# A change to a kernel

A Trainium2 kernel in Tile. Each change is traced through the code before it is run; then its result is given, and at the end why.

## The inputs

From the reference program:

~~~python
D_MODEL = 1024
BATCH = 1
SEQ = 512
DEPTH = 1
CHUNK = 64
QBLK = 128
N_MIXERS = 4
N_MEM = 256
ATT_HEADS = 16
ATT_HD = D_MODEL // ATT_HEADS
ML_HEADS = 4
ML_DK = D_MODEL // 2 // ML_HEADS
ML_DV = D_MODEL // ML_HEADS
GLA_HEADS = 4
GLA_DK = D_MODEL // 2 // GLA_HEADS
GLA_DV = D_MODEL // GLA_HEADS
GLA_RANK = 16
GLA_TAU = 16.0
XA_HEADS = 4
XA_HD = D_MODEL // XA_HEADS
D_FF = 2816
CONV_W = 3
DN_ALPHA = (2.0 * DEPTH) ** 0.25
DN_BETA = (8.0 * DEPTH) ** -0.25
LN_EPS = 1e-5
RMS_EPS = 1e-6
FOX_F_BIAS = 2.0
ML_F_BIAS = 3.0
SB_IN = 3 * D_MODEL
FOX_IN = 3 * D_MODEL + ATT_HEADS
ML_WIDTHS = [ML_HEADS * ML_DK, ML_HEADS * ML_DK, ML_HEADS * ML_DV, ML_HEADS * ML_DV, ML_HEADS, ML_HEADS]
GLA_WIDTHS = [GLA_HEADS * GLA_DK, GLA_HEADS * GLA_DK, GLA_HEADS * GLA_DV, GLA_HEADS * GLA_DV, GLA_RANK]
F32 = jnp.float32
DEPTH_2 = 2
N_A = DEPTH_2 // 2
N_B = DEPTH_2 - N_A
EPS = 1e-6
D_FF_2 = ((8 * D_MODEL + 3 * 256 - 1) // (3 * 256)) * 256
SSM_EXPAND = 2
CONV_W_2 = 4
def setup_inputs(seed=0):
    out = dict(first_inputs(seed))
    for name, value in second_inputs(seed + 1).items():
        if name != "x":
            out[name + "_2"] = value
    return out
def setup_inputs(seed=0):
    import zlib
    import numpy as np
    out = dict(_drawn_inputs(seed))
    spreads = {}
    factors = {'ffn_conv_b': 3.667, 'cmp_pos_k_2': 7.18}
    for name, (base, spread) in spreads.items():
        noise = np.random.default_rng([zlib.crc32(name.encode()), seed]).standard_normal(out[name].shape)
        drawn = base * np.exp(spread * noise) if base else spread * noise
        out[name] = __import__('jax').numpy.asarray(drawn.astype(out[name].dtype))
    for name, factor in factors.items():
        out[name] = (out[name] * factor).astype(out[name].dtype)
    return out
~~~

## The kernel

This version passes the check below. Parts that the changes do not touch are left out, as marked.

~~~python
import math
from contextlib import ExitStack
import numpy as np
import concourse.bass as bass
import concourse.tile as tile
from concourse import mybir
from concourse.masks import make_identity
from concourse._compat import with_exitstack
F32 = mybir.dt.float32
FR = mybir.dt.float32r
BF = mybir.dt.bfloat16
AF = mybir.ActivationFunctionType
ALU = mybir.AluOpType
AX = mybir.AxisListType
P = 128
T = 512
D = 1024
NT = 4
NK = 8
ALPHA = 2.0 ** 0.25
LN_EPS = 1e-5
# ... lines 22 to 27 stand in the diff
NFF = 22
MOD_ORDER = (0, 1, 2, 3, 4, 5, 12, 13, 6, 7, 8, 9, 10, 11)
COLS = {}
def _col_layout():
    at = 0
    for name, n in (("ln_g", 24), ("ln_b", 24), ("ffn_conv", 132), ("ffn_conv_b", 44),
                    ("npre_mix", 16), ("npre_ffn", 16), ("npost_mix", 16), ("npost_ffn", 16),
                    ("kv_norm", 8), ("mod_b", 96), ("kv_mod_b", 16),
# ... lines 36 to 39 left out
NCOLS = _col_layout()
class Stream:
    def __init__(self, nc, pool, plan, raw_bufs, hl_bufs, ahead):
        self.nc, self.pool, self.plan = nc, pool, plan
        self.rb, self.hb, self.ahead = raw_bufs, hl_bufs, ahead
        self.at = 0
        self.n_dma = 0
        self.n_split = 0
# ... lines 48 to 53 stand in the diff
        t = self.pool.tile([P, 1024], F32, name=f"raw{i}", tag="raw", bufs=NRAW)
        self.nc.sync.dma_start(t[:, :w], ap)
        self.raw[i] = t
    def _split(self, i):
        w = self.plan[i][2]
        t = self.raw.pop(i)
        if i in self.apart:
            h, l = [[self.apart[i]() for _ in range(2)] for _ in range(2)]
            for k in range(2):
                sl = slice(k * 512, (k + 1) * 512)
                self.nc.scalar.copy(h[k], t[:, sl])
                self.nc.vector.tensor_sub(l[k], t[:, sl], h[k].bitcast(F32))
            self.hl[i] = (h, l)
            return
        h, l = self.hl[i] = self._pair(i)
# ... lines 69 to 74 stand in the diff
    def split_part(self, i, k):
        if k == 0:
            self.hl[i] = self._pair(i)
        h, l = self.hl[i]
        sl = slice(k * 512, (k + 1) * 512)
        self.nc.scalar.copy(h[:, sl], self.raw[i][:, sl])
        self.nc.vector.tensor_sub(l[:, sl], self.raw[i][:, sl], h[:, sl].bitcast(F32))
    def fill(self, upto):
        upto = min(upto, len(self.plan) - 1)
# ... lines 84 to 89 left out
    def group(self, names, aheads):
        at = self.at
        return [self.take(n, a, at) for n, a in zip(names, aheads)]
    def take(self, name, ahead=None, oldest=None):
        i = self.at
        assert self.plan[i][0] == name, (self.plan[i][0], name)
        self.fill(i + (self.ahead if ahead is None else ahead))
        self.at += 1
        oldest = i if oldest is None else oldest
        while self.n_dma < min(self.n_split + self.rb, len(self.plan)):
            self._dma(self.n_dma)
            self.n_dma += 1
        if self.hook and i == oldest:
            self.hook(i)
        return self.hl.pop(i)
def run_gens(*gens):
    live = [[g, float(next(g)), 0.0] for g in gens]
    stuck = set()
    while live:
# ... lines 109 to 113 left out
        except StopIteration:
            live.remove(e)
            stuck.clear()
            continue
        if c is None:
            stuck.add(id(e))
        else:
            e[2] += c
            stuck.clear()
def rev(ap, lo, hi):
    a = ap[:, hi - 1:hi]
    return bass.AP(tensor=a.tensor, offset=a.offset, ap=[list(a.ap[0]), [-1, hi - lo]])
@with_exitstack
def kernel_body(ctx: ExitStack, tc: tile.TileContext, ins, out, dbg=None):
    nc = tc.nc
    dbg = dbg or {}
    mm = nc.tensor.matmul
    V, S, G = nc.vector, nc.scalar, nc.gpsimd
    cp = ctx.enter_context(tc.tile_pool(name="cp", bufs=1))
    wp = ctx.enter_context(tc.tile_pool(name="wp", bufs=1))
    bp = ctx.enter_context(tc.tile_pool(name="bp", bufs=1))
# ... lines 135 to 139 left out
    def nm(s):
        uid[0] += 1
        return f"{s}_{uid[0]}"
    def gt(shape=(P, 1024), dt=F32, name="g"):
        return bp.tile(list(shape), dt, name=nm(name), tag="g", bufs=NG)
    def st(shape=(P, 512), dt=F32, name="s"):
        return bp.tile(list(shape), dt, name=nm(name), tag="s", bufs=NS)
    def bank(name="b"):
        return pp.tile([P, 512], F32, name=nm(name), tag="b", bufs=8)
    def small(w, name, bufs=3):
        return sp.tile([P, w], F32, name=nm(name), tag=name, bufs=bufs)
    def xt_pair():
        h = bp.tile([P, NK, T], FR, name=nm("xTh"), tag="xTh", bufs=1)
        l = bp.tile([P, NK, T], FR, name=nm("xTl"), tag="xTl", bufs=1)
        return h, l
    def f(ap):
        return ap.bitcast(F32)
# ... lines 157 to 161 left out
    G.memset(sbmask, 0.0)
    G.affine_select(out=sbmask, in_=sbmask, compare_op=ALU.is_gt, fill=NEG, base=0,
                    pattern=[[-1, P]], channel_multiplier=1)
    mhalf = cp.tile([P, 1], F32, name="mhalf")
    G.memset(mhalf, -0.5)
    onesr = cp.tile([P, P], FR, name="onesr")
    onesf = onesr.bitcast(F32)
    one = st((P, P), name="one")
    G.memset(one, 1.0)
    V.tensor_copy(onesr, one)
    dtb = cp.tile([32, 2], F32, name="dtb")
    nc.scalar.dma_start(dtb, ins["dtp"])
    sel = cp.tile([64, 32], F32, name="sel")
    nc.scalar.dma_start(sel, ins["sel"])
    cmaskb = cp.tile([P, P], BF, name="cmaskb")
    G.memset(cmaskb, 0.0)
    G.affine_select(out=cmaskb, in_=cmaskb, compare_op=ALU.is_ge, fill=NEG, base=0,
                    pattern=[[1, P]], channel_multiplier=-1)
    cols = cp.tile([P, NCOLS], F32, name="cols")
    nc.scalar.dma_start(cols, ins["cols"])
    def col(name, i, n=1):
        at = COLS[name][0] + i
        return cols[:, at:at + n]
    plan = []
    def add(name, key, w=1024):
        ap = ins[key]
        return [(name, ap[i], w) for i in range(ap.shape[0])]
    w_sbv = add("sbv", "w_sbv")
    w_sbqk = add("sbqk", "w_sbqk")
# ... lines 191 to 198 stand in the diff
        for n in FFN_GROUPS:
            for j in range(j0, j0 + n):
                plan.extend([u[j], u[NFF + j]])
            for h in range(2):
                plan.extend(d[h * 11 + j0 // 2: h * 11 + (j0 + n) // 2])
            j0 += n
    plan_ffn("w_f1u", "w_f1d", "f1")
    w_ssm = {k: add("ssm" + k, "w_ssm" + k, 256 if k == "dt" else 1024) for k in ("dt", "z", "x", "B", "C")}
    plan += [w_ssm["B"][0], w_ssm["dt"][0], w_ssm["C"][0]] + w_ssm["x"][:4]
    for g in range(4):
        plan += w_ssm["z"][4 * g:4 * g + 4]
        if g < 3:
            plan += [w_ssm["B"][g + 1], w_ssm["C"][g + 1]] + w_ssm["x"][4 * g + 4:4 * g + 8]
    plan += add("ssmo", "w_ssmo")
    plan_ffn("w_f2u", "w_f2d", "f2")
    nsaq = add("nsaq", "w_nsaq")
    plan += add("wkv", "w_kv") + add("cmp", "w_cmp") + nsaq[:4] + add("nsag", "w_nsag", 384) + nsaq[4:]
# ... lines 216 to 221 stand in the diff
        mm(o, ll, rh, start=False, stop=stop)
    def split(psrc, h, l, scale=None):
        if scale is None:
            S.copy(h, psrc)
            V.tensor_sub(l, psrc, f(h))
        else:
            S.mul(h, psrc, scale)
            V.scalar_tensor_tensor(l, psrc, scale, f(h), ALU.mult, ALU.subtract)
    def ws_unit(b, u, x, c0, c1):
        h, l = u
        for k in range(NK):
            sl = slice(k * P, (k + 1) * P)
            mm3(b[:, c0:c1], h[:, sl], l[:, sl], x[0][:, k, c0:c1], x[1][:, k, c0:c1],
                k == 0, k == NK - 1)
    def staggered(names, unit, evac, rest):
        us = ws.group(names, [0] * len(names))
        bs = [bank() for _ in us]
        rest = list(rest)
        for q in range(len(us) + 1):
            while rest and rest[0][0] <= q:
                rest.pop(0)[1]()
                if not rest:
                    ws.fill(ws.at + 1)
            if q < len(us):
                unit[q](us[q], bs[q], (0, 256))
        for q, (u, b) in enumerate(zip(us, bs)):
# ... lines 248 to 250 left out
    def ws_stage(name, n, x, evac, stag=0, tail=None):
# ... lines 252 to 254 left out
        for q in range(stag, n):
            u = ws.take(name)
# ... lines 257 to 260 left out
    def drive(gen):
        for _ in gen:
# ... lines 263 to 272 left out
    def tails(stages, *places):
        return [(q, lambda t=NT + i: run_stages(stages, t)) for i, q in enumerate(places)]
    def down(name, kts, half0, half1, stages=(), last=True, final=False, nl=NL, apart=0):
# ... lines 276 to 283 left out
        for hf, u in units[:2 * n - nl]:
            if u == 0:
                bs[hf] = [bank() for _ in range(NT)]
            while kts[2 * u] is None or kts[2 * u + 1] is None:
                yield None
            w = ws.take(name)
# ... lines 290 to 296 left out
        while any(k is None for k in kts):
            yield None
        if nl:
            for i in range(apart):
                ws.apart[ws.at + nl - 1 - i] = lambda: st(dt=FR, name="wx")
            wl = ws.group([name] * nl, [0] * (nl - 1) + [NWH - nl + apart])
            for hf in range(2):
                bs[hf] = bs[hf] or [bank() for _ in range(NT)]
        early = 0
        for t in range(NT):
# ... lines 307 to 315 left out
            if last and t == NT - 1:
                late = [s for s in stages if s[0] < 2]
                run_stages([s for s in stages if s[0] > 1], t)
                ws.fill(ws.at + 2)
# ... lines 320 to 323 left out
    def to_xT(src, t, x, ga, gb):
        sl = slice(t * P, (t + 1) * P)
        x32 = gt((P, NK, P), name="x32")
        bs = [bank() for _ in range(2)]
        for k in range(NK):
# ... lines 329 to 331 left out
        for i in range(4):
            V.tensor_scalar(x32[:, 4 + i, :], bs[1][:, i * P:(i + 1) * P], ga(4 + i), gb(4 + i), ALU.mult, ALU.add)
        for q in range(2):
            ks = slice(4 * q, 4 * q + 4)
            S.copy(x[0][:, ks, sl], x32[:, ks, :])
            V.tensor_sub(x[1][:, ks, sl], x32[:, ks, :], f(x[0][:, ks, sl]))
    def rstd(var, eps, name="rs"):
        ve = small(1, "ve")
        V.tensor_scalar(ve, var, eps, None, ALU.add)
        r = small(1, name)
        G.tensor_tensor(r, ve, mhalf, ALU.pow)
        return r
    def rstd_sum(ss):
        ve = small(1, "ve")
        V.tensor_scalar(ve, ss, 1.0 / D, RMS_EPS, ALU.mult, ALU.add)
        r = small(1, "rs")
        G.tensor_tensor(r, ve, mhalf, ALU.pow)
        return r
    h = [None] * NT
    hsp = tc.dram_tile([T, D], F32, name="hsp")
    modc = cp.tile([P, 112], F32, name="modc")
    modp = [None]
    crow = cp.tile([P, D], F32, name="crow")
    class Mods:
# ... lines 356 to 359 left out
        def start(self):
            src = ins["c"]
            nc.scalar.dma_start(crow, bass.AP(tensor=src.tensor, offset=src.offset, ap=[[0, P], [1, D]]))
        def _load(self, upto):
            while self.loaded < min(upto, len(self.order)):
                r = st(name="mraw")
                nc.scalar.dma_start(r, ins["w_mod"][self.order[self.loaded]])
                self.raw.append(r)
                self.loaded += 1
        def step(self, n=1):
            for _ in range(n):
                self._step()
        def _step(self):
# ... lines 373 to 382 left out
            r = self.raw.pop(0)
# ... lines 384 to 401 left out
    def diag_prep(cl, n):
        gh = sp.tile([P, n], FR, name=nm("gh"), tag="gh", bufs=2)
# ... lines 404 to 407 left out
        for src in (f(gh), gl):
            d = st((P, n, P), FR, name="dg")
            V.tensor_tensor(d, ident.unsqueeze(1).to_broadcast([P, n, P]),
                            src.unsqueeze(2).to_broadcast([P, n, P]), ALU.mult)
            ds.append(d)
        return ds
    def diag_rows(ds):
        b = bank()
        for q, d in enumerate(ds):
            mm(b, onesr, d.rearrange("p a b -> p (a b)"), start=q == 0, stop=q == 1)
        return b
    def gate_row(gate, npost):
# ... lines 420 to 422 left out
        gp = gt(name="gp")
        for hf in range(2):
            ds = diag_prep(gc[:, hf * 4:hf * 4 + 4], 4)
            yield gp
            S.copy(gp[:, hf * 512:(hf + 1) * 512], diag_rows(ds))
        yield gp
    rows = {}
    def row(key, i):
        t = gt(name="row")
        src = ins[key]
        nc.scalar.dma_start(t, bass.AP(tensor=src.tensor, offset=src.offset + i * D, ap=[[0, P], [1, D]]))
        return t
    stats = {}
    def ln_half(t, b, hf):
        sl = slice(hf * 512, (hf + 1) * 512)
        V.scalar_tensor_tensor(h[t][:, sl], h[t][:, sl], ALPHA, b, ALU.mult, ALU.add)
# ... lines 439 to 441 left out
    def ln_stat(t):
        mv = small(2, "mv")
        V.bn_aggr(mv, stats.pop(t))
        stats[t] = mv, rstd(mv[:, 1:2], LN_EPS)
    def ln_norm(t, cut=512):
        mv, r = stats.pop(t)
        xh = gt(name="xh")
        nmr = small(1, "nmr")
        V.scalar_tensor_tensor(nmr, mv[:, 0:1], -1.0, r, ALU.mult, ALU.mult)
        S.activation(xh[:, :cut], h[t][:, :cut], AF.Identity, bias=nmr, scale=r)
        if cut < D:
            V.tensor_scalar(xh[:, cut:], h[t][:, cut:], mv[:, 0:1], r, ALU.subtract, ALU.mult)
        return xh
    x = xt_pair()
    for q in range(4):
        r = wp.tile([P, 1024], F32, name=f"xraw{q}", tag="raw", bufs=NRAW)
        nc.sync.dma_start(r, ins["xT"][:, 2 * q:2 * q + 2, :].rearrange("p k t -> p (k t)"))
        if q == 0:
            ws._dma(0)
            ws.n_dma = 1
        r3 = r.rearrange("p (k t) -> p k t", k=2)
        if q:
            S.copy(x[0][:, 2 * q:2 * q + 2, :], r3)
            V.tensor_sub(x[1][:, 2 * q:2 * q + 2, :], r3, f(x[0][:, 2 * q:2 * q + 2, :]))
            continue
        for k in range(2):
            S.copy(x[0][:, k, :], r3[:, k, :])
            V.tensor_sub(x[1][:, k, :], r3[:, k, :], f(x[0][:, k, :]))
            ws.split_part(0, k)
        ws.n_split = 1
    vs = [gt(name="v") for _ in range(NT)]
    def v_proj():
        yield 8 * 5.2
        for hf in range(2):
            bs = [bank() for _ in range(NT)]
            for u in range(4):
                w = ws.take("sbv")
                for kk in range(2):
                    for t in range(NT):
                        k = 2 * u + kk
                        ts_mm(bs[t], w, kk, (x[0][:, k, :], x[1][:, k, :]), t, k == 0, k == NK - 1)
                yield 5.2
            for t in range(NT):
                S.copy(vs[t][:, hf * 512:(hf + 1) * 512], bs[t])
    drive(v_proj())
    att = [None] * 8
    qk = {}
    sk = {}
    SB_GRP = ((0, 1), (2,), (3,))
# ... lines 491 to 497 stand in the diff
                mm3(b, w[0][:, sl], w[1][:, sl], x[0][:, k, :], x[1][:, k, :], k == 0, k == NK - 1)
                if k % 2:
# ... lines 500 to 511 stand in the diff
                for i in grp:
# ... lines 513 to 521 stand in the diff
                S.activation(kp[:, :at], b[:, :at], AF.Sigmoid, scale=-0.125)
                S.activation(sg[:, :at], b[:, :at], AF.Sigmoid, scale=0.125)
                a0 = 0
                for i in grp:
                    w = (i + 1) * P
                    kr = rev(kp, a0, a0 + w)
                    V.tensor_tensor_scan(kr, kr, kr, 1.0, ALU.mult, ALU.bypass)
                    a0 += w
# ... lines 530 to 536 left out
    def sb_b(j):
        yield 2 * 3.5
        ob = bank()
        for hh in range(2):
            wt = {}
            for grp in ((0,), (1,), (2, 3)):
# ... lines 543 to 550 left out
                S.copy(o[:, :at], b[:, :at])
# ... lines 552 to 557 left out
            for s in range(NT):
                mm(ob[hh * 64:hh * 64 + 64, s * P:], vs[s][:, c:c + 64], wt[s],
                   start=s == 0, stop=s == NT - 1)
                yield 0.6
        for i in range(NT):
            sk.pop((j, 0, i)), sk.pop((j, 1, i))
        o = gt((P, 2, T), FR, name="att")
        split(ob, o[:, 0, :], o[:, 1, :])
        att[j] = (o[:, 0, :], o[:, 1, :])
# ... lines 567 to 588 stand in the diff
            for k in range(NK):
                sl = slice(k * P, (k + 1) * P)
                m = memT[k // 4]
                mm3(b[:, :256], w[0][:, sl], w[1][:, sl], m[0][:, k % 4, :], m[1][:, k % 4, :],
                    k == 0, k == NK - 1)
            o = st((P, 2, 256), FR, name="kT")
            split(b[:, :256], o[:, 0, :], o[:, 1, :])
            kT[i] = o
# ... lines 597 to 602 stand in the diff
            bs = [bank() for _ in range(2)]
            for u in range(4):
                w = ws.take("mv")
                for m in range(2):
                    for kk in range(2):
                        k = 2 * u + kk
                        mt = memT[k // 4]
                        ml = slice(m * P, (m + 1) * P)
                        mm3(bs[m], mt[0][:, k % 4, ml], mt[1][:, k % 4, ml],
                            w[0][:, kk * 512:(kk + 1) * 512], w[1][:, kk * 512:(kk + 1) * 512],
                            k == 0, k == NK - 1)
# ... lines 614 to 618 left out
    def residual(t, src, grow, brow):
        G.tensor_tensor(h[t], src, grow, ALU.mult)
        G.tensor_tensor(h[t], h[t], brow, ALU.add)
    def ln_stage(name, kts, idx):
# ... lines 623 to 630 left out
        def after(t):
# ... lines 632 to 634 left out
            residual(t, xh.pop(t), *rows)
            if idx == 0:
                if "ln0" in dbg:
                    nc.sync.dma_start(dbg["ln0"][t * P:(t + 1) * P, :], h[t])
                G.dma_start(hsp[t * P:(t + 1) * P, :], h[t])
# ... lines 640 to 642 left out
    def load_h(src):
        for t in range(NT):
            h[t] = gt(name="h")
# ... lines 646 to 648 left out
    for it in range(10):
        ws.hook = (lambda i: mods.step(2)) if it < 8 else None
        if it == 8:
            mods.finish()
        gens = []
        if it < 8:
            gens.append(sb_dense(it))
        if 1 <= it <= 8:
# ... lines 657 to 666 stand in the diff
            mixo, lst, tail = ln_stage("mixo", att, 0)
            gens.append(mixo)
        run_gens(*gens)
    x = lst["x"]
    if "ln0" in dbg:
        for _, go in tail:
            go()
        return
    qT = [None] * 8
    def xa_evac(i, b):
        o = gt((P, 2, T), FR, name="xq")
# ... lines 678 to 680 left out
    def xa_scores(hp):
        yield NT * 1.7
        pend = None
        tb = [bank("pT") for _ in range(4)]
# ... lines 685 to 689 left out
        for t in range(NT):
            tl = slice(t * P, (t + 1) * P)
            b = bank()
            for hh in range(2):
                for dk in range(2):
                    i = 4 * hp + 2 * hh + dk
                    mm3(b[:, hh * 256:(hh + 1) * 256], qT[i][:, 0, tl], qT[i][:, 1, tl],
# ... lines 697 to 715 left out
        for q in range(4):
            o = gt((P, 2, T), FR, name="pxT")
            split(tb[q], o[:, 0, :], o[:, 1, :])
            pxT[hp, q] = o
    def xa_out(hp):
        yield 5.2
        for hh in range(2):
            for dk in range(2):
# ... lines 724 to 729 left out
                o = gt((P, 2, T), FR, name="xo")
                split(b, o[:, 0, :], o[:, 1, :])
                att[i] = (o[:, 0, :], o[:, 1, :])
                yield 1.3
    def seq(*gens):
        gens = list(gens)
        tot = [next(g) for g in gens]
        yield sum(tot)
        for g in gens:
            yield from g
# ... lines 740 to 748 stand in the diff
    memT.clear()
    load_h(hsp)
    xao, lst, tail = ln_stage("xao", att, 1)
    run_gens(xa_out(1), xao)
    x = lst["x"]
    if "ln1" in dbg:
        for _, go in tail:
# ... lines 756 to 760 left out
    ws.hook = lambda i: mods.step(2)
    def conv3(b, i):
        c = st(name="c3")
        S.activation(c, b, AF.Identity, bias=col("ffn_conv_b", i), scale=col("ffn_conv", 2 * 44 + i))
        if behind:
            behind.pop(0)()
        V.scalar_tensor_tensor(c[:, 1:], b[:, :T - 1], col("ffn_conv", 44 + i), c[:, 1:], ALU.mult, ALU.add)
        V.scalar_tensor_tensor(c[:, 2:], b[:, :T - 2], col("ffn_conv", i), c[:, 2:], ALU.mult, ALU.add)
        return c
    def ffn(tag, act, tail, amid=()):
        amid = list(amid)
        j0 = 0
        for gi, n in enumerate(FFN_GROUPS):
            held = {}
            kk = []
            def evac(i, b, j0=j0, kk=kk, held=held, gi=gi):
                j = j0 + i // 2
                o = act(j, i % 2, b, held)
                if o is not None:
                    kk.append(o)
                    if gi == 2 and amid:
                        amid.pop(0)()
# ... lines 783 to 786 left out
    def act1(j, which, b, held):
        c = conv3(b, which * NFF + j)
        if which == 0:
            behind.append(lambda: S.activation(c, c, AF.Gelu_apprx_tanh))
            held[0] = c
            return None
        g = held.pop(0)
        o = gt((P, 2, T), FR, name="pT")
# ... lines 795 to 797 left out
        behind.append(gate)
        return (o[:, 0, :], o[:, 1, :])
    for gi, kk in ffn("f1", act1, tail):
        while behind:
            behind.pop(0)()
        if gi < 2:
            def part(t, b, hf, gi=gi):
                sl = slice(hf * 512, (hf + 1) * 512)
                if gi == 0:
                    V.scalar_tensor_tensor(h[t][:, sl], h[t][:, sl], ALPHA, b, ALU.mult, ALU.add)
                else:
                    V.tensor_add(h[t][:, sl], h[t][:, sl], b)
            drive(down("f1d", kk, lambda t, b: part(t, b, 0), lambda t, b: part(t, b, 1), last=False))
# ... lines 811 to 822 left out
    def rms_a(t):
        xh[t] = gt(name="xh")
        ss = small(1, "ss")
        S.activation(xh[t], h[t], AF.Square, accum_out=ss)
# ... lines 827 to 829 left out
    def rms_c(t):
        r = rr.pop(t)
# ... lines 832 to 836 left out
    def norm2(t):
        z = ln_norm(t)
        for eng, sl in ((G, slice(640, 1024)), (V, slice(0, 640))):
            eng.tensor_tensor(h[t][:, sl], z[:, sl], grow[:, sl], ALU.mult)
            eng.tensor_tensor(h[t][:, sl], h[t][:, sl], brow[:, sl], ALU.add)
# ... lines 842 to 848 left out
    def ada(sc, sh, gname, gidx):
        a = small(8, "adaA", bufs=3)
        V.scalar_tensor_tensor(a, modc[:, sc * 8:sc * 8 + 8], 1.0, col(gname, gidx * 8, 8), ALU.add, ALU.mult)
        return (lambda k: a[:, k:k + 1]), (lambda k: modc[:, sh * 8 + k:sh * 8 + k + 1])
    ws.hook = None
    mods.finish()
    aA, aB = ada(1, 0, "npre_mix", 0)
    def after2(t):
        if state["x"] is None:
            state["x"] = xt_pair()
        to_xT(xh.pop(t), t, state["x"], aA, aB)
    acsr = st((72, T), FR, name="acsr")
    chk = st(name="chk")
    nc.scalar.dma_start(chk[64:72], ins["chunk"])
    G.tensor_copy(acsr[64:72, :], chk[64:72])
# ... lines 864 to 871 left out
    acsd = tc.dram_tile([64, T], F32, name="acsd")
    dts = {}
    def dt_steps():
        yield 1.0
        r = slice(0, 32)
        b = dts.pop("b")
        xb, u, w, dt_, d = (st(name=n) for n in ("dx", "du", "dw", "dt", "dd"))
        S.activation(xb[r], b[r], AF.Identity, bias=dtb[:, 0:1])
        S.activation(u[r], xb[r], AF.Abs)
        S.activation(u[r], u[r], AF.Exp, scale=-1.0)
        an = small(1, "an", 1)
        S.activation(an[r], dtb[:, 1:2], AF.Exp)
        V.tensor_scalar(w[r], u[r], 1.0, None, ALU.add)
# ... lines 885 to 890 left out
        V.scalar_tensor_tensor(dt_[r], xb[r], 0.0, dt_[r], ALU.max, ALU.add)
        yield 0.1
        acs, tl = u, d
        V.tensor_scalar(w[r], dt_[r], an[r], -1.0, ALU.mult, ALU.mult)
        el = small(4, "el", 1)
        for c in range(NT):
            cs = slice(c * P, (c + 1) * P)
            V.tensor_tensor_scan(acs[r, cs], w[r, cs], w[r, cs], 0.0, ALU.add, ALU.bypass)
        a3 = acs[r].rearrange("p (c t) -> p c t", c=NT)
        S.copy(acsr[0:32, :], acs[r])
        V.tensor_sub(acsr[32:64, :], acs[r], f(acsr[0:32, :]))
        G.dma_start(acsd, f(acsr[0:64, :]))
        S.activation(el[r], a3[:, :, P - 1], AF.Exp)
        for c in range(NT):
            cs = slice(c * P, (c + 1) * P)
            S.activation(tl[r, cs], acs[r, cs], AF.Exp, scale=-1.0, bias=acs[r, c * P + P - 1:c * P + P])
# ... lines 907 to 911 left out
        for q, src in enumerate((dt_, tl)):
# ... lines 913 to 917 left out
        mm(b3[:, :P], onesf[:32, :], dg[r, :P], start=True, stop=True)
        V.tensor_copy(dec, b3[:, :P].rearrange("p (c j) -> p c j", c=NT))
        yield 0.7
    def conv4(b, i, c):
        S.activation(c, b, AF.Identity, bias=col("ssm_conv_b", i), scale=col("ssm_conv", 72 + i))
        for k in range(1, 4):
            V.scalar_tensor_tensor(c[:, k:], b[:, :T - k], col("ssm_conv", (3 - k) * 24 + i), c[:, k:],
                                   ALU.mult, ALU.add)
        silu()
        raw_c.append(c)
    raw_c = []
    def silu():
        if raw_c:
            c = raw_c.pop()
            S.activation(c, c, AF.Silu)
    xs, Bn, Cn, yst, sz = {}, {}, {}, {}, {}
    def in_evac(kind, i, b):
# ... lines 935 to 946 left out
        else:
            if i % 2 == 0:
                xs[i // 2] = gt((P, 2, T), name="xs")
            conv4(b, i, xs[i // 2][:, i % 2, :])
    def in_unit(u, b, c0, c1, m=P):
        for k in range(NK):
            sl = slice(k * m, (k + 1) * m)
            mm3(b[:m, c0:c1], u[0][:, sl], u[1][:, sl], x[0][:, k, c0:c1], x[1][:, k, c0:c1], k == 0, k == NK - 1)
    def in_dense(seq_):
        yield 5.2 * len(seq_)
        for kind, i in seq_:
            u = ws.take("ssm" + kind)
            b = bank()
            in_unit(u, b, 0, T)
            in_evac(kind, i, b)
            yield 5.2
    class Group:
# ... lines 964 to 966 left out
        def P(self):
            g, hs = self.g, self.hs
            self.selh = selh = gt((72, 8, P), FR, name="selh")
            S.copy(selh[0:64], sel[:, hs].unsqueeze(2).to_broadcast([64, 8, P]))
            for q in range(2):
                G.dma_start(selh[64 + 4 * q:68 + 4 * q],
                            acsd[32 * q + 8 * g:32 * q + 8 * g + 8, :].rearrange("j (c t) -> c j t", c=NT))
            bc = gt((P, 2, T), name="bc")
# ... lines 975 to 979 left out
            S.copy(self.B, b)
            b = bank()
            for c in range(NT):
                cs = slice(c * P, (c + 1) * P)
                mm(b[:, cs], Bn[g][:, cs], Cn[g][:, cs], start=True, stop=True)
            Bn.pop(g)
            S.copy(self.CB, b)
            self.sel2 = st((64, 8, 64), FR, name="sel2")
            S.copy(self.sel2, sel[:, hs].unsqueeze(2).to_broadcast([64, 8, 64]))
            self.xdt = []
        def X(self, c):
            g, hs = self.g, self.hs
            cs = slice(c * P, (c + 1) * P)
            if c % 2 == 0:
                xd = gt((P, 2, T), name="xd")
# ... lines 995 to 1005 left out
        def St(self, c):
            b = bank()
            mm(b, self.B[:, c * P:(c + 1) * P], self.xt.pop(c), start=True, stop=True)
            s = st(name="S")
            if c == 0:
                S.copy(s, b)
# ... lines 1012 to 1016 left out
            self.S.append(s)
        def A(self, j):
            m = self.m[j] = gt((P, 2, T), name="M")
            for hh in range(2):
                b = bank()
                mm(b, self.selh[:, 2 * j + hh, :], acsr, start=True, stop=False)
                mm(b.rearrange("p (c t) -> p c t", c=NT), identb, cmaskb.unsqueeze(1).to_broadcast([P, NT, P]),
# ... lines 1024 to 1026 left out
            mm(b, self.sel2[:, 2 * j:2 * j + 2, :].rearrange("p a b -> p (a b)"), acsr[0:64, :], start=True, stop=True)
# ... lines 1028 to 1089 left out
    def keep(i):
        y = yst[i // 2][:, i % 2, :]
        if 2 <= i < 10:
            hi, lo = xy[0][:, i - 2, :], xy[1][:, i - 2, :]
        else:
            o = gt((P, 2, T), FR, name="yT")
            hi, lo = o[:, 0, :], o[:, 1, :]
# ... lines 1097 to 1121 left out
    def post_stage(name, kts, gp, ypart, ab, final=None, done=None):
# ... lines 1123 to 1141 left out
        def add(t):
            r = r1.pop(t)
            for hf in range(2):
                sl = slice(hf * 512, (hf + 1) * 512)
                V.scalar_tensor_tensor(h[t][:, sl], yg.pop((t, hf)), r, h[t][:, sl], ALU.mult, ALU.add)
            if final is None:
                rms_a(t)
            else:
                final(t)
# ... lines 1151 to 1199 left out
    ws.hook = lambda i: mods.step(2)
# ... lines 1201 to 1209 left out
        for _, go in tail:
# ... lines 1211 to 1225 left out
    def ffn2(tag, gate, npost, tail, ab, final=None, done=None):
        yp, rows = {}, gate_row(gate, npost)
        gps = []
        for gi, kk in ffn(tag, act2, tail, [lambda: gps.append(next(rows))] * 3):
            if gi == 2:
                break
            def part(t, b, hf, gi=gi):
# ... lines 1233 to 1250 left out
    def affine(t, dst, tmp, ga, gb):
        sl = slice(t * P, (t + 1) * P)
        for k in range(NK):
# ... lines 1254 to 1257 left out
            if k % 4 == 3:
                ks = slice(k - 3, k + 1)
# ... lines 1260 to 1273 left out
    _, tail = ffn2("f2", 5, ("npost_ffn", 0), tail, kv_after, done=spill0)
    x = state["x"]
    ws.hook = None
# ... lines 1277 to 1287 left out
    G.affine_select(out=camask, in_=camask, compare_op=ALU.is_ge, fill=NEG, base=0,
                    pattern=[[-1, P]], channel_multiplier=1)
# ... lines 1290 to 1292 left out
        G.affine_select(out=cpmask[:, t, :], in_=cpmask[:, t, :], compare_op=ALU.is_ge, fill=NEG,
                        base=t * P - 31, pattern=[[-16, 32]], channel_multiplier=1)
# ... lines 1295 to 1439 left out
        for hh in range(2):
# ... lines 1441 to 1443 left out
        for hh in range(2):
# ... lines 1445 to 1489 left out
    def cmp_scores(hf, t):
        tp, i = t // 2, t % 2
        if i == 0:
            cs_[hf, tp] = bank("cs")
            mm(cs_[hf, tp].rearrange("p (t e c) -> p t e c", t=2, e=8), identb,
               cpmask[:, 2 * tp:2 * tp + 2].unsqueeze(2).to_broadcast([P, 2, 8, 32]), start=True, stop=False)
        b, q = cs_[hf, tp], qc.pop(t)
        for pr in range(4):
            at = i * 256 + pr * 64
            mm(b[:, at:at + 64], q[:, pr * P:(pr + 1) * P], KB[:, hf], start=False, stop=i == 1 and pr == 3)
    def cmp_soft_a(hf, tp):
        b = cs_.pop((hf, tp)).rearrange("p (e c) -> p e c", e=16)
# ... lines 1502 to 1508 left out
    def cmp_soft_b(hf, tp):
        p = pc[hf, tp]
        sm = small(16, "csm", 2)
        V.tensor_reduce(sm, p, AX.X, ALU.add)
# ... lines 1513 to 1516 left out
        G.tensor_tensor(p, p, sm.unsqueeze(2).to_broadcast([P, 16, 32]), ALU.mult)
    def cmp_turn(hf, q):
# ... lines 1519 to 1523 left out
        if q:
            pc.pop((hf, 0)), pc.pop((hf, 1))
        yield
        o = pcT[2 * hf + q] = spare(1, "pcT")
        S.copy(o[:, 0, :], b)
        yield
        V.tensor_sub(o[:, 1, :], b, f(o[:, 0, :]))
    def spare(q, name):
        return wp.tile([P, 2, T], FR, name=nm(name), tag=("wh", "wl", "raw")[q], bufs=(NWH, NWH, NRAW)[q])
# ... lines 1533 to 1535 left out
    def q_stack(pr):
# ... lines 1537 to 1541 left out
        for hh in range(2):
            rs = slice(hh * 64, hh * 64 + 64)
            S.copy(o[rs, hh], b[rs])
        yield
        for hh in range(2):
# ... lines 1547 to 1550 left out
    def at_s(it, q):
        pr, hh, br = it
        K = Kx[br, 2 * (pr // 4) + hh]
        qs = Qs[pr][:, hh]
        b = sbank[q]
        at = 0
        for i in A_GRP[q]:
            w = (i + 1) * P
            tl = slice(i * P, (i + 1) * P)
            o = b[:, at:at + w]
            mm(o, qs[:, tl], K[:, 1, :w], start=True, stop=False)
            mm(o, qs[:, tl], K[:, 0, :w], start=False, stop=False)
            mm(b[:, at + w - P:at + w], identb, camask, start=False, stop=True)
# ... lines 1564 to 1567 left out
        at = 0
# ... lines 1569 to 1572 left out
    def at_x(it, q):
        if q == 0:
            px[it] = {}, small(4, "asm", 4), gt(name="p")
        tiles, sm, big = px[it]
        p = big[:, q * 512:(q + 1) * 512] if q < 2 else st((P, 256), name="p")
        at = 0
# ... lines 1579 to 1585 left out
        pr, hh, br = it
# ... lines 1587 to 1589 left out
    def at_r(it):
        tiles, sm, _ = px[it]
        for i in (3, 1) if it[0] > 1 else (1,):
            G.tensor_scalar(tiles[i], tiles[i], sm[:, i:i + 1], None, ALU.mult)
    def at_r2(it):
        tiles, sm, _ = px[it]
        V.tensor_scalar(tiles[2], tiles[2], sm[:, 2:3], None, ALU.mult)
    def at_r0(it):
        tiles, sm, _ = px[it]
# ... lines 1599 to 1601 left out
    def at_t(it, q):
        tiles, b, at = px[it][0], tbank[q], 0
# ... lines 1604 to 1610 left out
        if q == 2:
            px.pop(it)
        pt[it].append((b, at))
    def at_l(it):
        banks, pt[it] = pt[it], {}
        for q, (grp, (b, at)) in enumerate(zip(T_GRP, banks)):
# ... lines 1617 to 1623 left out
    def at_v(it):
        pr, hh, br = it
        e = 2 * (pr // 4) + hh
        if br == 0:
# ... lines 1628 to 1630 left out
            mm(o, VB[rs, pr // 4], blk[rs, 1], start=True, stop=False)
            mm(o, VB[rs, pr // 4], blk[rs, 0], start=False, stop=False)
        o = ob[pr, hh]
        wt = pt.pop(it)
        for s_ in range(NT):
            v = vHL[br, s_ // 2][:, s_ % 2, e]
            mm(o[:, s_ * P:], v, wt[s_][1], start=False, stop=False)
            mm(o[:, s_ * P:], v, wt[s_][0], start=False, stop=br == 1 and s_ == NT - 1)
    def at_c(it):
        pr, hh, br = it
        if br:
            o = ob.pop((pr, hh))
# ... lines 1643 to 1645 left out
            S.copy(tmp[0:64], o[64:128])
            V.tensor_add(ob[pr][hh * 64:hh * 64 + 64], o[0:64], tmp[0:64])
    def at_o(it):
        pr, hh, br = it
        if hh and br:
            o, k = ob.pop(pr), gt((P, 2, T), FR, name="oT")
            if pr < 7:
                G.tensor_copy(k[:, 0, :], o)
                G.tensor_sub(k[:, 1, :], o, f(k[:, 0, :]))
# ... lines 1655 to 1665 left out
    def first_scores():
        sbank.extend(bank("sc") for _ in A_GRP)
# ... lines 1668 to 1675 left out
    hT.clear(), hsd.clear(), XX.clear()
# ... lines 1677 to 1679 left out
    ws.rb = 1
# ... lines 1681 to 1699 left out
    tbank = [bank("tp") for _ in T_GRP]
    for n in range(-1, len(items)):
# ... lines 1702 to 1736 left out
        if 26 <= n < 29:
            ws.fill(ws.at + n - 26)
# ... lines 1739 to 1742 left out
    Kx.clear(), vHL.clear(), pcT.clear()
    for t in range(NT):
        kk_[t] = None
    ws.rb = NRAW
    for t in range(NT):
        h[t] = gt(name="h")
        G.dma_start(h[t], hsp[t * P:(t + 1) * P, :])
# ... lines 1750 to 1753 left out
    if "xm1" in dbg:
        for _, go in tail:
# ... lines 1756 to 1762 left out
def _ws(w):
    k, m = w.shape
    return w.reshape(k // P, P, m // P, P).transpose(2, 1, 0, 3).reshape(m // P, P, k // P * P)
def _ts(w):
    k, n = w.shape
    return w.reshape(k // 256, 2, P, n // 512, 512).transpose(3, 0, 2, 1, 4).reshape(-1, P, 1024)
def _cols(a):
    return np.ascontiguousarray(a, dtype=np.float32).reshape(-1, P).T
def layout(i):
    i = {k: np.asarray(v) for k, v in i.items()}
    a = {}
# ... lines 1774 to 1780 stand in the diff
    a["w_sbqk"] = _ws(sb[:, :2 * D])
    a["w_mixo"] = _ts(i["mix_wo"][0])
    kv = i["xa_wkv"][0]
    a["w_mk"], a["w_mv"] = _ws(kv[:, :D]), _ts(kv[:, D:])
    a["w_xaq"], a["w_xao"] = _ws(i["xa_wq"][0]), _ts(i["xa_wo"][0])
    a["w_f1u"], a["w_f1d"] = _ws(i["ffn_up"][0]), _ts(i["ffn_down"][0])
    sw = i["ssm_w_in_2"][0]
    a["w_ssmz"], a["w_ssmx"] = _ws(sw[:, :2048]), _ws(sw[:, 2048:4096])
    a["w_ssmB"], a["w_ssmC"] = _ws(sw[:, 4096:4608]), _ws(sw[:, 4608:5120])
    a["w_ssmdt"] = sw[:, 5120:].reshape(NK, P, 32).transpose(1, 0, 2).reshape(1, P, NK * 32)
# ... lines 1791 to 1795 left out
    a["w_cmp"] = w1.reshape(2, 4, 4, P, 256).transpose(0, 1, 3, 2, 4).reshape(8, P, 1024)
    a["w2"] = np.stack([i["cmp_w2_k_2"], i["cmp_w2_v_2"]]).reshape(2, 2, P, 64).transpose(2, 0, 1, 3)
    ps = np.stack([i["cmp_pos_k_2"], i["cmp_pos_v_2"]])
    a["pe"] = ps.reshape(2, 2, 8, 2, 64).transpose(3, 4, 0, 1, 2).reshape(P, 2, 2, 8)
    order = [(2 * gp + r) * 4 + j for gp in range(2) for j in range(4) for r in range(2)]
    wq = i["nsa_w_q_2"][0]
    a["w_nsaq"] = _ts(wq[:, :D].reshape(D, 16, 64)[:, order].reshape(D, D))
    wg = wq[:, D:].reshape(D, 16, 3)[:, order].reshape(NK, P, 48)
    a["w_nsag"] = wg.transpose(1, 0, 2).reshape(1, P, NK * 48)
    a["w_nsao"] = _ts(i["nsa_w_o_2"][0].reshape(16, 64, D)[order].reshape(D, D))
    half = 8
    inv = np.float32(500000.0) ** (-np.arange(half, dtype=np.float32) / np.float32(half))
    ang = np.arange(T, dtype=np.float32)[:, None] * inv[None, :].astype(np.float32)
    cs, sn = np.cos(ang), np.sin(ang)
    rope = np.stack([np.concatenate([cs, cs], 1), np.concatenate([-sn, sn], 1)], axis=1)
    a["rope"] = rope.reshape(NT, P, 2, 16).transpose(1, 0, 2, 3).astype(np.float32)
    mw = np.concatenate([i["mod_w_2"][0], i["mod_w_2"][1], i["kv_mod_w_2"]], axis=1)
    a["w_mod"] = mw.T.reshape(112, P, 2, 512).transpose(0, 2, 1, 3)
    a["c"] = i["c_2"].reshape(1, D)
# ... lines 1815 to 1817 left out
    parts = {
# ... lines 1819 to 1823 left out
        "ssm_d": np.repeat(i["ssm_d_2"].reshape(-1), 64),
# ... lines 1825 to 1829 left out
def kernel(**inputs):
# ... lines 1831 to 1835 left out
    feed, ins = {}, {}
    for name, a in arrays.items():
        feed[f"in_{name}_dram"] = a
        ins[name] = nc.dram_tensor(f"in_{name}_dram", a.shape, mybir.dt.from_np(a.dtype), kind="ExternalInput").ap()
    out = nc.dram_tensor("out_0_dram", (T, D), F32, kind="ExternalOutput").ap()
    with _tile.TileContext(nc) as tc:
        kernel_body(tc, ins, out)
    r = _run(nc, [feed], core_ids=[0])
    return r.results[0]["out_0_dram"].reshape(1, T, D)
~~~

## The check

Each version is built for the chip and then run in the instruction-level simulator with its race detector on. The run must end, and the outputs must be finite and agree with the reference within bounds. A version can fail by a data race, a semaphore race, a deadlock, NaN or inf, wrong values, a read of memory that it has not written, or a refusal by the build. The simulator fills memory that was never written with NaN and refuses most reads of bytes that still belong to an earlier tile. Tile gives a tile its slot at its first write; tiles of one tag take their slots in the order in which the code first writes them, while other ready work may be reordered; a deadlock over slots is found when the kernel is built.

## Change 1, to the kernel above

~~~diff
--- before.py
+++ after.py
@@ -22,6 +22,7 @@
 RMS_EPS = 1e-6
 NEG = -1e30
 STAG = 5
+LEAD = 1.0
 NL = 4
 NRAW, NWH = 4, 6
 FFN_GROUPS = (6, 8, 8)
@@ -48,6 +49,7 @@
         self.raw = {}
         self.hl = {}
         self.hook = None
+        self.kept = {}
         self.apart = {}
     def _dma(self, i):
         name, ap, w = self.plan[i]
@@ -69,6 +71,8 @@
         self.nc.scalar.copy(h[:, :w], t[:, :w])
         self.nc.vector.tensor_sub(l[:, :w], t[:, :w], h[:, :w].bitcast(F32))
     def _pair(self, i):
+        if i in self.kept:
+            return self.kept[i](), self.kept[i]()
         h = self.pool.tile([P, 1024], FR, name=f"wh{i}", tag="wh", bufs=self.hb)
         l = self.pool.tile([P, 1024], FR, name=f"wl{i}", tag="wl", bufs=self.hb)
         return h, l
@@ -191,8 +195,12 @@
     plan += w_sbv
     for j in range(8):
         plan += [w_sbqk[j], w_sbqk[8 + j]]
-    plan += add("mk", "w_mk") + add("mixo", "w_mixo")
-    plan += add("xaq", "w_xaq") + add("mv", "w_mv") + add("xao", "w_xao")
+    w_mem = add("mem", "memT")
+    kept = [len(plan), len(plan) + 1]
+    plan += w_mem + add("mk", "w_mk") + add("mixo", "w_mixo")
+    plan += add("xaq", "w_xaq")
+    kept += [len(plan), len(plan) + 1]
+    plan += w_mem + add("mv", "w_mv") + add("xao", "w_xao")
     def plan_ffn(up, down, tag):
         u, d = add(tag + "u", up), add(tag + "d", down)
         j0 = 0
@@ -216,6 +224,7 @@
     plan += add("nsao", "w_nsao")
     plan_ffn("w_f3u", "w_f3d", "f3")
     ws = Stream(nc, wp, plan, NRAW, NWH, 2)
+    ws.kept = {i: lambda: gt(dt=FR, name="mem") for i in kept}
     def mm3(o, lh, ll, rh, rl, start, stop):
         mm(o, lh, rl, start=start, stop=False)
         mm(o, lh, rh, start=False, stop=False)
@@ -491,7 +500,7 @@
     def sb_dense(j):
         yield 10.4
         for which in range(2):
-            w = ws.take("sbqk")
+            w = ws.take("sbqk", min(2, 15 - 2 * j - which))
             b = bank()
             for k in range(NK):
                 sl = slice(k * P, (k + 1) * P)
@@ -500,12 +509,22 @@
                     yield 1.3
             o = gt((P, 2, T), FR, name="qk")
             split(b, o[:, 0, :], o[:, 1, :])
-            qk[j, which] = o
+            lo, hi = slice(0, 64), slice(64, 128)
+            if which == 0:
+                q = qk[j, 0] = gt((P, 2, T), FR, name="qs")
+                for hh, to, r, part in ((0, lo, lo, 0), (0, hi, lo, 1), (1, lo, hi, 1), (1, hi, hi, 0)):
+                    nc.sync.dma_start(f(q[to, hh, :]), f(o[r, part, :]))
+            else:
+                k2 = qk[j, 1] = [gt((P, 2, T), FR, name="ks") for _ in range(2)]
+                for hh, r in enumerate((lo, hi)):
+                    for to in (lo, hi):
+                        nc.sync.dma_start(f(k2[hh][to]), f(o[r]))
     def sb_a(j):
-        yield 2 * 2.2
-        q, k = qk.pop((j, 0)), qk.pop((j, 1))
+        yield 2 * 2.2 + LEAD
+        yield LEAD
+        q, ks = qk.pop((j, 0)), qk.pop((j, 1))
         for hh in range(2):
-            r = slice(hh * 64, hh * 64 + 64)
+            k = ks[hh]
             for gi, grp in enumerate(SB_GRP):
                 b = bank()
                 at = 0
@@ -513,9 +532,8 @@
                     w = (i + 1) * P
                     tl = slice(i * P, (i + 1) * P)
                     o = b[:, at:at + w]
-                    mm(o, q[r, 0, tl], k[r, 1, :w], start=True, stop=False)
-                    mm(o, q[r, 0, tl], k[r, 0, :w], start=False, stop=False)
-                    mm(o, q[r, 1, tl], k[r, 0, :w], start=False, stop=False)
+                    mm(o, q[:, hh, tl], k[:, 1, :w], start=True, stop=False)
+                    mm(o, q[:, hh, tl], k[:, 0, :w], start=False, stop=False)
                     mm(b[:, at + w - P:at + w], identb, sbmask, start=False, stop=True)
                     at += w
                 sg, kp = st(name="sg"), st(name="kp")
@@ -567,22 +585,11 @@
     memT = []
     kT = [None] * 8
     vm = [None] * 2
-    memraw = []
-    def mem_dma(eng):
-        for q in range(2):
-            r = gt((P, 4, 256), name="memraw")
-            eng.dma_start(r, ins["memT"][:, 4 * q:4 * q + 4, :])
-            memraw.append(r)
-    def mem_split():
-        memT.clear()
-        for r in memraw:
-            mh, ml = gt((P, 4, 256), FR, name="mh"), gt((P, 4, 256), FR, name="ml")
-            S.copy(mh, r)
-            V.tensor_sub(ml, r, f(mh))
-            memT.append((mh, ml))
-        memraw.clear()
+    def mem_take():
+        memT[:] = [tuple(m.rearrange("p (k t) -> p k t", k=4) for m in u) for u in ws.group(["mem"] * 2, [0, 1])]
     def mem_k():
         yield 8 * 2.6
+        mem_take()
         for i in range(8):
             w = ws.take("mk")
             b = bank()
@@ -597,6 +604,7 @@
             yield 2.6
     def mem_v():
         yield 8 * 2.6
+        mem_take()
         for m in range(2):
             vm[m] = (gt(dt=FR, name="vmh"), gt(dt=FR, name="vml"))
         for hf in range(2):
@@ -657,10 +665,7 @@
             gens.append(sb_a(it - 1))
         if it >= 2:
             gens.append(sb_b(it - 2))
-        if it == 7:
-            mem_dma(nc.sync)
         if it == 8:
-            mem_split()
             gens.append(mem_k())
         if it == 9:
             load_h(ins["x"])
@@ -740,9 +745,7 @@
     def q_part(n, **kw):
         base = [0]
         return ws_stage("xaq", n, x, None, **kw)
-    mem_dma(G)
     drive(ws_stage("xaq", 4, x, xa_evac, stag=4, tail=tail))
-    mem_split()
     run_gens(ws_stage("xaq", 4, x, lambda i, b: xa_evac(4 + i, b)), xa_scores(0))
     att = [None] * 8
     run_gens(seq(mem_v(), xa_out(0)), xa_scores(1))
@@ -1774,7 +1777,7 @@
     x = i["x"].reshape(T, D)
     a["x"] = x
     a["xT"] = x.T.reshape(NK, P, T).transpose(1, 0, 2)
-    a["memT"] = i["mem"].reshape(256, D).T.reshape(NK, P, 256).transpose(1, 0, 2)
+    a["memT"] = i["mem"].reshape(256, D).T.reshape(2, 4, P, 256).transpose(0, 2, 1, 3).reshape(2, P, 1024)
     a["ln_g"], a["ln_b"] = i["ln_g"].reshape(3, D), i["ln_b"].reshape(3, D)
     sb = i["sb_win"][0]
     a["w_sbv"] = _ts(sb[:, 2 * D:])
~~~

### Trace

1. The hunks, in order.
- `LEAD = 1.0`: a scheduling cost only.
- `self.kept`, `_pair`: kept plan entries take their hi/lo pair from tag "g" instead of "wh"/"wl".
- Plan: two "mem" entries come before "mk" and two more before "mv".
- `ws.kept`: `gt(dt=FR, name="mem")`, shape [128,1024], tag "g".
- `sb_dense`: lookahead becomes `min(2, 15 - 2*j - which)`.
- `sb_dense` tail: new FR tiles "qs" (one) and "ks" (two), shape [128,2,512], tag "g", filled by `nc.sync.dma_start` SBUF to SBUF from `o`.
- `sb_a`: an extra yield; two K=128 matmuls replace three K=64 ones.
- `mem_dma` and `mem_split` are removed; `mem_take` is called in `mem_k` and `mem_v`.
- `layout`: `memT` becomes [2,128,1024].

2. Plan indices. "sbv" is `_ts` of [1024,1024], 8 units, indices 0-7. "sbqk" is 8-23, so `kept` starts as [24,25]. Then mk is 26-33, mixo 34-41, xaq 42-49, so `kept` gains [50,51]. Then mv is 52-59. Does take order match plan order? `sb_dense(7)` runs at it=7 and takes 22 and 23. `mem_k` at it=8 takes 24, 25, then mk. `mem_v` starts inside `seq` after both xaq stages have taken 42-49, and `mem_take()` follows the first yield. The name assert holds at every take.

3. Lookahead. For j=0: min(2,15)=2. For j=6, which=1: index 21, ahead 2, fill to 23. For j=7, which=0: index 22, ahead 1, fill to 23. For which=1: index 23, ahead 0. Entry 24 is therefore not split before it=8. `ws.group(["mem"]*2,[0,1])` fills to 24, then to 26. The body of `fill` is left out. For the second copy, xaq take 48 with ahead 2 fills to 50 and take 49 fills to 51, so four "g" tiles become live during `xa_scores(0)`. The removed `mem_dma(G)` and `mem_split()` allocated the same four before that stage, plus two raw tiles. Pressure at that point drops.

4. memT layout. `mem.T` is [1024,256]. The reshape (2,4,P,256) gives d = q*512 + kk*128 + p. After the transpose, unit q holds [p, kk*256+m]. `rearrange("p (k t) -> p k t", k=4)` gives [p,kk,m]. `mem_k` reads `memT[k // 4]`, `[:, k % 4, :]`, which is d = k*128+p, as required. `_split` writes both tiles over width 1024 (`S.copy`, `tensor_sub`) before any matmul reads them. Each unit is the tuple (h,l), matching `m[0]` and `m[1]`.

5. Arithmetic of the stacked scores. `o` rows 0-63 are head 0 and rows 64-127 are head 1; part 0 is hi and part 1 is lo. The four q DMAs write:
- `q[lo,0]` = head 0 hi
- `q[hi,0]` = head 0 lo
- `q[lo,1]` = head 1 lo
- `q[hi,1]` = head 1 hi

All four quarters are written. `k2[hh][to] = o[r]` puts head hh, both parts, on both partition halves, so all bytes are written. The first matmul gives (qh+ql)·kl and the second (qh+ql)·kh. That is the old three terms plus ql·kl, so the values are right.

6. PSUM flags. In group (0,1), i=0 writes columns 0-127 with start=True and finishes with the mask matmul. Then i=1 starts at columns 128-383. The Trainium skill, "PSUM — Partial Sum Buffer", states that a first matmul clears bits and leaves data, so the finished columns survive. The removed instruction was a TensorE matmul with start=False, and it carried no flag or wait. Output partitions stay at 128.

7. Ordering of the new DMAs. They read `o` after `split` and write tracked pool tiles, so Tile adds the waits. The DMAs into one tile name disjoint bytes: different partitions or a different `hh`. They share the SP queue with `_dma` weight loads. Can a cycle form? A qs DMA waits for `split`, which waits for matmuls on weights whose `_dma` was traced earlier. A later raw load waits for a raw slot, freed by `_split` on ScalarE and VectorE. That closes unless a "g" slot is missing, which is step 8.

8. Slots of tag "g". Before, each j held two tiles from `sb_dense(j)` to the end of `sb_a(j)`. Now it holds three (qs, two ks), plus a transient `o`. At it=7 the live set is:
- `vs`: 4
- `att[0..4]`: 5, with `att[5]` arriving
- q/ks for j=6: 3
- q/ks for j=7: 3, plus `o`
- tiles from left-out lines

That is about 17, against about 14 plus 2 memraw = 16 before. At it=8 the old code held vs 4, att 6-7, qk 2, raw 2 and split 4; the new code holds vs 4, att 6-7, q/ks 3 and mem 4, one fewer. The value of `NG` is left out. The new peak of about 17-18 does not exceed the old it=8 peak of about 18-19, so a slot deadlock is not indicated.

9. Operand legality of the DMAs. `f(q[to, hh, :])` and `f(o[r, part, :])` are both bitcast to F32. The Trainium skill, "DMA: Bandwidth & Descriptors", states that a float32r destination always counts as a cast and that casts run only from GpSimd. With both sides viewed as float32 it is a plain copy, legal on SP. Partitions come from dim 0 only: 64 rows, runs of 2 KiB or 4 KiB. The DMA itself closes.

10. Who writes the float32r matmul operands? `q` and `k2` are allocated as FR and read by `mm` as FR. Their only writer is now a DMA whose destination is typed F32. Compare the printed producers of FR operands:
- `S.copy(h, ...)` and `V.tensor_sub(l, ...)` write FR-typed outputs.
- `onesr` is filled by memset on a separate F32 tile and then `V.tensor_copy(onesr, one)`, although `onesf` exists.
- `acsr[64:72]` is loaded to `chk` and then copied with `G.tensor_copy`.
- `selh` is filled by `G.dma_start(selh[...], acsd[...])` with an FR destination, a casting DMA on GpSimd.

Every printed FR operand is written under type FR, several by a detour that costs an extra instruction. The new DMAs are the only printed case of an F32-typed write feeding an FR matmul. The bytes are already rounded, having come from `split`, but that is a fact about values. A build check on the producer's output type would see F32. The Trainium skill does not say whether such a check exists. The detours in the code are the evidence for it.

11. Weighing. Indices, layout, coverage, arithmetic, flags and ordering close in steps 2-7. Slot pressure in step 8 is a small open risk. The riskiest new access is `mm(o, q[:, hh, tl], k[:, 1, :w], ...)` on FR tiles written through `f(...)` by SP DMAs, and no printed line closes it. If the rule exists, it is met at build on every schedule, before any run. If it does not, the version passes. The kernel's consistent avoidance of this pattern makes refusal somewhat the likelier. The forecast is a refusal by the build.

Verdict before the run: the build refuses it (chance of passing: 42 in 100).

### Result

The version passed the check.

## Why change 1 passed

A near version deadlocked:

~~~text
DeadlockException: Deadlock detected!
Tile raw30_1975 (needed by I-1976, InstDMACopy from kernel.py::56) is waiting for a slot of tag 'raw' of pool 'wp' (bufs=4); all of that tag's slots are held by raw26_1525, raw27_1629, raw28_1740, raw29_1842.
Tile ml_323_1948 (needed by I-1950, InstTensorTensor from kernel.py::591) is waiting for a slot of tag 'g' of pool 'bp' (bufs=17); all of that tag's slots are held by att_101_873, att_144_1086, att_188_1298, att_231_1509, att_274_1720, att_316_1931, ks_318_1937, ks_319_1938, memraw_279_1734, mh_320_1943, mh_322_1947, ml_321_1944, qs_299_1833, v_4_134, v_5_135, v_6_136, v_7_137.
[cut]
~~~

From that version to this one (the hunks that bear on the fault; 4 others are left out):

~~~diff
--- before.py
+++ after.py
@@ -71,4 +72,6 @@
         self.nc.vector.tensor_sub(l[:, :w], t[:, :w], h[:, :w].bitcast(F32))
     def _pair(self, i):
+        if i in self.kept:
+            return self.kept[i](), self.kept[i]()
         h = self.pool.tile([P, 1024], FR, name=f"wh{i}", tag="wh", bufs=self.hb)
         l = self.pool.tile([P, 1024], FR, name=f"wl{i}", tag="wl", bufs=self.hb)
@@ -193,6 +196,10 @@
     for j in range(8):
         plan += [w_sbqk[j], w_sbqk[8 + j]]
-    plan += add("mk", "w_mk") + add("mixo", "w_mixo")
-    plan += add("xaq", "w_xaq") + add("mv", "w_mv") + add("xao", "w_xao")
+    w_mem = add("mem", "memT")
+    kept = [len(plan), len(plan) + 1]
+    plan += w_mem + add("mk", "w_mk") + add("mixo", "w_mixo")
+    plan += add("xaq", "w_xaq")
+    kept += [len(plan), len(plan) + 1]
+    plan += w_mem + add("mv", "w_mv") + add("xao", "w_xao")
     def plan_ffn(up, down, tag):
         u, d = add(tag + "u", up), add(tag + "d", down)
@@ -218,4 +225,5 @@
     plan_ffn("w_f3u", "w_f3d", "f3")
     ws = Stream(nc, wp, plan, NRAW, NWH, 2)
+    ws.kept = {i: lambda: gt(dt=FR, name="mem") for i in kept}
     def mm3(o, lh, ll, rh, rl, start, stop):
         mm(o, lh, rl, start=start, stop=False)
@@ -493,5 +501,5 @@
         yield 10.4
         for which in range(2):
-            w = ws.take("sbqk")
+            w = ws.take("sbqk", min(2, 15 - 2 * j - which))
             b = bank()
             for k in range(NK):
@@ -578,20 +586,9 @@
     kT = [None] * 8
     vm = [None] * 2
-    memraw = []
-    def mem_dma(eng):
-        for q in range(2):
-            r = gt((P, 4, 256), name="memraw")
-            eng.dma_start(r, ins["memT"][:, 4 * q:4 * q + 4, :])
-            memraw.append(r)
-    def mem_split():
-        memT.clear()
-        for r in memraw:
-            mh, ml = gt((P, 4, 256), FR, name="mh"), gt((P, 4, 256), FR, name="ml")
-            S.copy(mh, r)
-            V.tensor_sub(ml, r, f(mh))
-            memT.append((mh, ml))
-        memraw.clear()
+    def mem_take():
+        memT[:] = [tuple(m.rearrange("p (k t) -> p k t", k=4) for m in u) for u in ws.group(["mem"] * 2, [0, 1])]
     def mem_k():
         yield 8 * 2.6
+        mem_take()
         for i in range(8):
             w = ws.take("mk")
@@ -668,8 +666,5 @@
         if it >= 2:
             gens.append(sb_b(it - 2))
-        if it == 7:
-            mem_dma(nc.sync)
         if it == 8:
-            mem_split()
             gens.append(mem_k())
         if it == 9:
~~~

The tightest place is tag "g". The deciding rule comes from the message: `bufs=17`, and a tile that finds every slot held waits.

The near version has the stacked scores and still calls `mem_split()`. Its holders add to 17: six `att`, four `v`, one `qs`, two `ks`, two `mh`, one `ml` and `memraw_279_1734`. `ml_323_1948` is the 18th. Its writer, `V.tensor_sub(ml, r, f(mh))`, reads the second raw tile, which `mh_322_1947` was already copied from and which is the only `memraw` among the holders, so that slot cannot be freed first. The message is cut, so the rest of the cycle is not printed. The build gave no program.

The original kernel also calls `mem_split()`, but there a q/k pair held two tiles instead of three, giving 17.

Here the raw copies come through `_dma` in tag "raw", and `_pair` takes only hi and lo from `ws.kept`. At the mem split in `it == 8` that is 6 + 4 + 3 + 4 = 17, which fits with no spare; the seventh `att` must wait for a release. `min(2, 15 - 2 * j - which)` stops the fill at entry 23; an unclamped take of entry 22 would likely split a mem entry into "g" during `sb_dense(7)` (not run).

The build accepted the `f(...)` DMAs into FR tiles. On a chip: not run.

The trace in hindsight. Step 10 went wrong: "A build check on the producer's output type would see F32." It assumed a check that no skill page states, and step 11 rested the forecast on it. The detours it cited start from tiles typed F32 (`one`, `chk`, `acsd`), though `acsd` holds `f(acsr[0:64, :])`, already written as FR. The Trainium skill, "DMA: Bandwidth & Descriptors", makes an FR destination a GpSimd cast, which accounts for `selh` being filled from GpSimd. The new DMAs copy `f(o[r])`, already written as FR by `split`, and step 9 had found them legal.

Step 8 miscounted. Its "old it=8 peak of about 18-19" held both raw tiles beside all four split tiles, but the first raw tile is released after its `tensor_sub`. The old peak is 4 + 6 + 2 + 5 = 17 and the new one 17: equal, not "one fewer", and not the "small" risk that step 11 called it. `NG` was left out.

To carry over. When a change adds long-lived tiles to a shared tag, count the holders at each first write, keeping a source tile until its last reader runs, and check how far a stream's lookahead allocates into that tag. A refusal should be forecast from a rule in the code or a skill page, not from a habit of the kernel.
